# Hybrid transformer layer: causal attention, depthwise convolution branch and squared-ReLU MLP

A Trainium2 kernel in Tile, and a series of changes to it. Each change is traced through the code, then its result is given.

The kernel normalises and transposes `x`, then projects it with `w_in` into gated convolution inputs and q, k and v. Each fp32 matrix product is formed on TensorE as three float32r matmuls of high and low parts, with weights streamed through four "raw" slots and split into three "wh" and three "wl" slots (units 24 to 27 into the first "ffh" and "ffl" tiles instead). An event list sorted by place interleaves the causal attention of 8 heads by 4 query tiles with the value projection, the last convolution taps, the layer norm of the convolution branch and the partial sums of the output projection `y0` and `y1`. After that come the residual add, a second norm, four chunks of a squared-ReLU MLP and the final norm, whose result is sent to `out` by DMA. Data dependences and slot releases order the engines; within a tag, tiles take slots in the order of their first writes.

## The inputs

The reference program's inputs, by name, type and shape:

~~~text
x: float32 [1, 512, 1024]
g_mix_norm: float32 [1, 1024]
w_in: float32 [1, 1024, 2560]
b_glu: float32 [1, 1024]
w_dw: float32 [1, 31, 1, 512]
b_dw: float32 [1, 512]
g_conv_ln: float32 [1, 512]
b_conv_ln: float32 [1, 512]
w_out: float32 [1, 1024, 1024]
g_mlp_norm: float32 [1, 1024]
w_mlp_in: float32 [1, 1024, 4096]
w_mlp_out: float32 [1, 4096, 1024]
g_final: float32 [1024]
~~~

## The kernel

This version passes the check below.

~~~python
from collections import deque
from contextlib import ExitStack
import numpy as np
import concourse.bass as bass
import concourse.tile as tile
from concourse import mybir
from concourse._compat import with_exitstack
F32 = mybir.dt.float32
FR = mybir.dt.float32r
AF = mybir.ActivationFunctionType
OP = mybir.AluOpType
AX = mybir.AxisListType
P = 128
D = 1024
S = 512
NT = S // P
KD = D // P
AW = 512
CW = 512
NH = 8
HD = 64
HALF = 8
DFF = 4096
TAPS = 31
EPS = 1e-6
MASKED = -(2.0 ** 127)
POOL_BLOCKS = (0, 2)
CHUNK = 8
LAG = 3
PSTEP = 384
PCOLS = 1664
WARM = 24
C_BG = 0
C_BDW = 8
C_GLN = 12
C_BLN = 16
C_WDW = 20
C_COS = C_WDW + 4 * TAPS
C_SIN = C_COS + NT * HALF
C_G = C_SIN + NT * HALF
C_END = C_G + KD
@with_exitstack
def hybrid_layer(ctx: ExitStack, tc: tile.TileContext, x, pack, w_in, w_out, g_mlp, w1, w2, g_fin, out):
    nc = tc.nc
    perm = ctx.enter_context(tc.tile_pool(name="perm", bufs=1))
    psum = ctx.enter_context(tc.tile_pool(name="psum", bufs=8, space=bass.MemoryType.PSUM))
    ctx.enter_context(tc.manual_schedule())
    def acc(name):
        return psum.tile([P, 512], F32, tag="ps", name=name)
    def bank(name):
        return psum.tile([P, 512], F32, tag="ps", name=name)
    def f32(ap):
        return ap.bitcast(F32)
    def stat(name):
        return perm.tile([P, 1], F32, tag="st", name=name, bufs=32)
    def colblock(w, c):
        return w[:, c * P:(c + 1) * P].rearrange("(a p) b -> p a b", p=P)
    def rowpair(w, k, c0):
        return w[k * P:(k + 2) * P, c0:c0 + 512].rearrange("(a p) b -> p a b", p=P)
    srcs = []
    for i in range(4):
        srcs += [colblock(w_in, 16 + i), colblock(w_in, 12 + i)]
    for w in range(3):
        srcs += [rowpair(w_in, k, w * AW) for k in range(0, KD, 2)]
    for k0 in (0, 4):
        for hf in range(2):
            srcs += [rowpair(w_out, k, hf * 512) for k in (k0, k0 + 2)]
    for c in range(DFF // P // CHUNK):
        srcs += [colblock(w1, c * CHUNK + b) for b in range(CHUNK)]
        for hf in range(2):
            srcs += [rowpair(w2, c * CHUNK + k, hf * 512) for k in range(0, CHUNK, 2)]
    raws, parts = {}, {}
    RAW, SPL = 4, 3
    def load_unit():
        n = len(raws)
        if n < len(srcs):
            raw = perm.tile([P, 1024], F32, tag="raw", name=f"raw{n}", bufs=RAW)
            nc.sync.dma_start(raw.rearrange("p (a b) -> p a b", a=srcs[n].shape[1]), srcs[n])
            raws[n] = raw
    def split_unit(hi_eng=None):
        n = len(parts)
        if n < len(srcs):
            hi = perm.tile([P, 1024], FR, tag="wh", name=f"wh{n}", bufs=SPL)
            lo = perm.tile([P, 1024], FR, tag="wl", name=f"wl{n}", bufs=SPL)
            if hi_eng is nc.vector:
                nc.vector.tensor_copy(hi, raws[n])
            else:
                nc.scalar.copy(hi, raws[n])
            nc.vector.tensor_sub(lo, raws[n], f32(hi))
            a = srcs[n].shape[1]
            parts[n] = (hi.rearrange("p (a b) -> p a b", a=a), lo.rearrange("p (a b) -> p a b", a=a))
            load_unit()
    def resident_unit(hi, lo):
        n = len(parts)
        raw = raws[n].rearrange("p (a b) -> p a b", a=srcs[n].shape[1])
        nc.scalar.copy(hi, raw)
        nc.vector.tensor_sub(lo, raw, f32(hi))
        parts[n] = None
        nunit[0] += 1
        load_unit()
    nunit = [0]
    def unit(ahead=2):
        n = nunit[0]
        nunit[0] += 1
        while len(parts) < min(n + 1 + ahead, len(srcs)):
            split_unit()
        return parts[n]
    bgq = {"dve": deque(), "pool": deque()}
    credit = {"dve": 0.0, "pool": 0.0}
    share = {"dve": 0.6, "pool": 0.97}
    def background(us):
        for e, q in bgq.items():
            credit[e] += us * share[e]
            while q and credit[e] >= q[0][0]:
                cost, fn = q.popleft()
                credit[e] -= cost
                fn()
            if not q:
                credit[e] = min(credit[e], 0.0)
    def mm3(ps, sh, sl, mh, ml, first, last):
        nc.tensor.matmul(ps, sh, mh, start=first, stop=False)
        nc.tensor.matmul(ps, sh, ml, start=False, stop=False)
        nc.tensor.matmul(ps, sl, mh, start=False, stop=last)
        background(3 * mh.shape[-1] / 2400)
    xt = [perm.tile([P, D], F32, tag="x", name=f"x{t}", bufs=NT) for t in range(NT)]
    pk = perm.tile([P, C_END], F32, name="pk")
    for t in range(2):
        nc.sync.dma_start(xt[t], x[t * P:(t + 1) * P, :])
    nc.sync.dma_start(pk, pack)
    load_unit()
    load_unit()
    for t in range(2, NT):
        nc.sync.dma_start(xt[t], x[t * P:(t + 1) * P, :])
    load_unit()
    load_unit()
    mhalf = perm.tile([P, 1], F32, name="mhalf")
    nc.gpsimd.memset(mhalf, -0.5)
    ident = perm.tile([P, P], F32, name="ident")
    nc.gpsimd.memset(ident, 1.0)
    nc.gpsimd.affine_select(ident, ident, pattern=[[-1, P]], base=0, channel_multiplier=1,
                            compare_op=OP.is_equal, fill=0.0)
    warm = bank("warm")
    for _ in range(WARM):
        nc.tensor.transpose(warm[:, 0:P], ident, ident)
    identr = perm.tile([P, P], FR, name="identr")
    nc.vector.tensor_copy(identr, ident)
    maskf = perm.tile([P, P], F32, name="maskf")
    nc.gpsimd.memset(maskf, 0.0)
    nc.gpsimd.affine_select(maskf, maskf, pattern=[[-1, P]], base=0, channel_multiplier=1,
                            compare_op=OP.is_ge, fill=MASKED)
    maskr = perm.tile([P, P], FR, name="maskr")
    nc.vector.tensor_copy(maskr, maskf)
    def rsqrt_of(ssq, scale, add, name):
        ms = stat(f"ms_{name}")
        nc.gpsimd.tensor_scalar(ms, ssq, scale, add, op0=OP.mult, op1=OP.add)
        r = stat(f"r_{name}")
        nc.gpsimd.tensor_tensor(r, ms, mhalf, op=OP.pow)
        return r
    phA = ExitStack()
    pa = phA.enter_context(tc.tile_pool(name="pa", bufs=1))
    xh = perm.tile([P, KD, S], FR, tag="xh", name="xh")
    xl = perm.tile([P, KD, S], FR, tag="xl", name="xl")
    def norm1(t):
        xn = pa.tile([P, D], F32, tag="ptah", name=f"xn{t}", bufs=2)
        ssq = stat(f"ssq{t}")
        nc.scalar.activation(xn, xt[t], AF.Square, accum_out=ssq)
        r = rsqrt_of(ssq, 1.0 / D, EPS, f"n1{t}")
        nc.vector.tensor_scalar(xn, xt[t], r, None, op0=OP.mult)
        return xn
    KORD = (0, 2, 4, 6, 1, 3, 5, 7)
    def transpose_half(xns, hf):
        banks = [acc(f"tx{hf}{b}") for b in range(4)]
        for s in range(2):
            for c in KORD:
                nc.tensor.transpose(banks[c // 2][:, (c % 2) * 256 + s * P:(c % 2) * 256 + (s + 1) * P],
                                    xns[s][:, c * P:(c + 1) * P], ident)
        for c in KORD:
            tp = banks[c // 2][:, (c % 2) * 256:(c % 2 + 1) * 256]
            g = pk[:, C_G + c:C_G + c + 1]
            h, l = xh[:, c, hf * 256:(hf + 1) * 256], xl[:, c, hf * 256:(hf + 1) * 256]
            nc.scalar.activation(h, tp, AF.Copy, scale=g)
            nc.vector.scalar_tensor_tensor(l, tp, g, f32(h), op0=OP.mult, op1=OP.subtract)
    def block(ps, w, mh, ml, cols=slice(0, S)):
        for n, k in enumerate(KORD):
            mm3(ps[:, cols], w[0][:, k], w[1][:, k], mh[:, k, cols], ml[:, k, cols], n == 0, n == KD - 1)
    H0, H1 = slice(0, S // 2), slice(S // 2, S)
    xns = [norm1(0), norm1(1)]
    split_unit()
    transpose_half(xns, 0)
    split_unit()
    xns = [norm1(2), norm1(3)]
    hins, accs = {}, {}
    def wtap(i, j):
        c = C_WDW + i * TAPS + j
        return pk[:, c:c + 1]
    def conv_dve(i, j):
        if j == 0:
            nc.vector.tensor_scalar(accs[i], hins[i][:, 0:S], wtap(i, 0), pk[:, C_BDW + i:C_BDW + i + 1],
                                    op0=OP.mult, op1=OP.add)
        else:
            nc.vector.scalar_tensor_tensor(accs[i], hins[i][:, j:j + S], wtap(i, j), accs[i],
                                           op0=OP.mult, op1=OP.add)
    def conv_pool(i, j):
        if j == 0:
            nc.gpsimd.tensor_scalar(accs[i], hins[i][:, 0:S], wtap(i, 0), pk[:, C_BDW + i:C_BDW + i + 1],
                                    op0=OP.mult, op1=OP.add)
        else:
            tmp = pa.tile([P, S], F32, tag="ctmp", name=f"ct{i}_{j}", bufs=3)
            nc.scalar.activation(tmp, hins[i][:, j:j + S], AF.Copy, scale=wtap(i, j))
            nc.gpsimd.tensor_tensor(accs[i], accs[i], tmp, op=OP.add)
    def glu(i, zg, za):
        sg = pa.tile([P, S], F32, tag="sg", name=f"sg{i}", bufs=1)
        nc.scalar.activation(sg, zg, AF.Sigmoid, bias=pk[:, C_BG + 4 + i:C_BG + 5 + i])
        hin = pa.tile([P, TAPS - 1 + S], F32, tag="hin", name=f"hin{i}", bufs=4)
        nc.gpsimd.memset(hin[:, 0:TAPS - 1], 0.0)
        nc.vector.scalar_tensor_tensor(hin[:, TAPS - 1:], za, pk[:, C_BG + i:C_BG + i + 1], sg,
                                       op0=OP.add, op1=OP.mult)
        hins[i] = hin
        accs[i] = pa.tile([P, S], F32, tag="acc", name=f"acc{i}", bufs=4)
        e, fn, cost = ("pool", conv_pool, 1.33) if i in POOL_BLOCKS else ("dve", conv_dve, 0.67)
        for j in range(TAPS):
            bgq[e].append((cost, lambda i=i, j=j: fn(i, j)))
    z = [bank(f"u{n}") for n in range(3)]
    w = [unit(0), unit(1)]
    block(z[0], w[0], xh, xl, H0)
    block(z[1], w[1], xh, xl, H0)
    transpose_half(xns, 1)
    w.append(unit(0))
    block(z[2], w[2], xh, xl, H0)
    for n in range(3):
        block(z[n], w[n], xh, xl, H1)
        if n == 1:
            glu(0, z[0], z[1])
            split_unit()
    for n in range(3, 8):
        zn = bank(f"u{n}")
        block(zn, unit(), xh, xl)
        z.append(zn)
        if n % 2:
            glu(n // 2, z[n - 1], z[n])
    qTh = pa.tile([P, 4, S], FR, name="qTh")
    qTl = pa.tile([P, 4, S], FR, name="qTl")
    kTh = pa.tile([P, 4, S], FR, name="kTh")
    kTl = pa.tile([P, 4, S], FR, name="kTl")
    vh = pa.tile([P, NT, AW], FR, name="vh")
    vl = pa.tile([P, NT, AW], FR, name="vl")
    def kmajor(banks, mh, ml, k, w, kk, first, last):
        for t in range(NT):
            ts = slice(t * P, (t + 1) * P)
            mm3(banks[t], mh[:, k, ts], ml[:, k, ts], w[0][:, kk], w[1][:, kk], first, last)
    def rope(nm, t, ps):
        qf = pa.tile([P, AW], F32, tag="pr", name=f"{nm}f{t}", bufs=LAG + 1)
        nc.scalar.activation(qf, ps, AF.Copy, scale=HD ** -0.5 if nm == "q" else 1.0)
        qv = qf.rearrange("p (h d) -> p h d", h=NH)
        cos = pk[:, C_COS + t * HALF:C_COS + (t + 1) * HALF].unsqueeze(1).to_broadcast([P, NH, HALF])
        sin = pk[:, C_SIN + t * HALF:C_SIN + (t + 1) * HALF].unsqueeze(1).to_broadcast([P, NH, HALF])
        rt = pa.tile([P, 4, NH, HALF], F32, tag="rope", name=f"rp{nm}{t}", bufs=1)
        x1, x2 = qv[:, :, 0:HALF], qv[:, :, HALF:2 * HALF]
        nc.vector.tensor_tensor(rt[:, 0], x1, cos, op=OP.mult)
        nc.vector.tensor_tensor(rt[:, 1], x2, sin, op=OP.mult)
        nc.vector.tensor_tensor(rt[:, 2], x2, cos, op=OP.mult)
        nc.vector.tensor_tensor(rt[:, 3], x1, sin, op=OP.mult)
        nc.vector.tensor_tensor(x1, rt[:, 0], rt[:, 1], op=OP.subtract)
        nc.vector.tensor_tensor(x2, rt[:, 2], rt[:, 3], op=OP.add)
        return qf
    def rope_transpose(nm, t, qf):
        tp = bank(f"tp{nm}{t}")
        for p in range(4):
            nc.tensor.transpose(tp[:, p * P:(p + 1) * P], qf[:, p * P:(p + 1) * P], ident)
        h, l = (qTh, qTl) if nm == "q" else (kTh, kTl)
        tv = tp.rearrange("p (a b) -> p a b", a=4)
        hs, ls = h[:, :, t * P:(t + 1) * P], l[:, :, t * P:(t + 1) * P]
        nc.scalar.copy(hs, tv)
        nc.vector.tensor_sub(ls, tv, f32(hs))
    def project(nm, late):
        banks = [acc(f"{nm}{t}") for t in range(NT)]
        for kp in range(0, KD, 2):
            w = unit()
            for kk in range(2):
                kmajor(banks, xh, xl, kp + kk, w, kk, kp + kk == 0, kp + kk == KD - 1)
                if late:
                    late.popleft()()
        return banks
    def roped(nm, banks):
        qfs = [rope(nm, t, banks[t]) for t in range(NT)]
        return deque(lambda t=t: rope_transpose(nm, t, qfs[t]) for t in range(NT))
    share["dve"] = 0.7
    qb = project("q", deque())
    share["dve"] = 0.42
    kb = project("k", roped("q", qb))
    late = roped("k", kb)
    share["dve"] = 0.2
    vb = [acc(f"v{t}") for t in range(NT)]
    for kp in range(0, KD, 2):
        w = unit(1) if kp < 2 else None
        for kk in range(2):
            k = kp + kk
            if kp < 2:
                kmajor(vb, xh, xl, k, w, kk, k == 0, False)
                late.popleft()()
                late.popleft()()
    slots = [(h, qt) for h in range(NH) for qt in range(NT)]
    scored, probs, pT, tps = {}, {}, {}, {}
    def scores(h, qt):
        p, r0 = h // 2, (h % 2) * HD
        rows = slice(r0, r0 + HD)
        n = (qt + 1) * P
        qs = slice(qt * P, (qt + 1) * P)
        sp = bank(f"s{h}{qt}")
        qh, ql = qTh[rows, p, qs], qTl[rows, p, qs]
        kh, kl = kTh[rows, p, 0:n], kTl[rows, p, 0:n]
        nc.tensor.matmul(sp[:, 0:n], qh, kh, start=True, stop=False)
        nc.tensor.matmul(sp[:, 0:n], qh, kl, start=False, stop=False)
        nc.tensor.matmul(sp[:, 0:n], ql, kh, start=False, stop=False)
        nc.tensor.matmul(sp[:, qs], identr, maskr, start=False, stop=True)
        nm = stat(f"nm{h}{qt}")
        scored[h, qt] = sp, nm
    def row_max(h, qt):
        n = (qt + 1) * P
        sp, nm = scored[h, qt]
        nc.vector.tensor_reduce(nm, sp[:, 0:n], AX.X, OP.max, negate=True)
    def exponentials(h, qt):
        n = (qt + 1) * P
        sp, nm = scored.pop((h, qt))
        pr = pa.tile([P, S], F32, tag="pr", name=f"pr{h}{qt}", bufs=LAG + 1)
        sm = stat(f"sm{h}{qt}")
        nc.scalar.activation(pr[:, 0:n], sp[:, 0:n], AF.Exp, bias=nm, accum_out=sm)
        probs[h, qt] = pr, sm
    def normalise(h, qt):
        n = (qt + 1) * P
        pr, sm = probs[h, qt]
        rs = stat(f"rs{h}{qt}")
        nc.vector.reciprocal(rs, sm)
        nc.gpsimd.tensor_scalar(pr[:, 0:n], pr[:, 0:n], rs, 1.0, op0=OP.mult, op1=OP.mult)
    def prob_transpose(h, qt):
        pr, _ = probs.pop((h, qt))
        tp = bank(f"pt{h}{qt}")
        for j in range(qt + 1):
            nc.tensor.transpose(tp[:, j * P:(j + 1) * P], pr[:, j * P:(j + 1) * P], ident)
        tps[h, qt] = tp
    def key_tiles(pt, qt):
        back = 256 if qt == 3 else 0
        c0 = qt * P - back
        v = pt[:, c0:c0 + PSTEP * (qt + 1)].rearrange("p (a b) -> p a b", b=PSTEP)
        return v[:, :, back:back + P]
    def prob_high(h, qt):
        tp = tps[h, qt]
        if qt == 0:
            pT[h] = [pa.tile([P, PCOLS], FR, tag="ptah", name=f"ph{h}", bufs=2),
                     pa.tile([P, PCOLS], FR, tag="ptal", name=f"pl{h}", bufs=2)]
        nc.scalar.copy(key_tiles(pT[h][0], qt), tp[:, 0:(qt + 1) * P].rearrange("p (a b) -> p a b", b=P))
    def prob_low(h, qt):
        ph, pl = pT[h]
        tv = tps.pop((h, qt))[:, 0:(qt + 1) * P].rearrange("p (a b) -> p a b", b=P)
        nc.vector.tensor_sub(key_tiles(pl, qt), tv, f32(key_tiles(ph, qt)))
    mix, outs = {}, {}
    def values(h):
        p = h // 2
        ph, pl = pT.pop(h)
        op = bank(f"o{h}")
        outs[h] = op
        cs = slice(p * P, (p + 1) * P)
        for j in range(NT):
            q0 = j * P
            seen = slice(PSTEP * j + q0, PSTEP * j + S)
            mm3(op[:, q0:], vh[:, j, cs], vl[:, j, cs], ph[:, seen], pl[:, seen], j == 0, j == NT - 1)
    def mix_high(h):
        rows = slice((h % 2) * HD, (h % 2 + 1) * HD)
        nc.scalar.copy(mix["h"][rows, h // 2], outs[h][rows])
    def mix_low(h):
        p, rows = h // 2, slice((h % 2) * HD, (h % 2 + 1) * HD)
        op = outs.pop(h)
        nc.vector.tensor_sub(mix["l"][rows, p], op[rows], f32(mix["h"][rows, p]))
    ys = {}
    cps, cbs, lnr, yT = {}, {}, {}, {}
    def ln_transpose(t):
        cps[t] = acc(f"cp{t}")
        for i in range(4):
            nc.tensor.transpose(cps[t][:, i * P:(i + 1) * P], accs[i][:, t * P:(t + 1) * P], ident)
    def ln_stats(t):
        st = perm.tile([P, 6], F32, tag="bn", name=f"bn{t}", bufs=2)
        nc.vector.bn_stats(st, cps[t])
        mv = perm.tile([P, 2], F32, tag="mv", name=f"mv{t}", bufs=2)
        nc.vector.bn_aggr(mv, st)
        lnr[t] = mv, rsqrt_of(mv[:, 1:2], 1.0, EPS, f"ln{t}")
    def ln_scale(t):
        mv, r = lnr.pop(t)
        ys[t] = pa.tile([P, CW], F32, tag="hin", name=f"y{t}", bufs=4)
        nc.vector.tensor_scalar(ys[t], cps.pop(t), mv[:, 0:1], r, op0=OP.subtract, op1=OP.mult)
    def ln_back(i):
        cbs[i] = bank(f"cb{i}")
        for t in range(NT):
            nc.tensor.transpose(cbs[i][:, t * P:(t + 1) * P], ys[t][:, i * P:(i + 1) * P], ident)
    def ln_store(i):
        yT[i] = pa.tile([P, S], F32, tag="acc", name=f"yT{i}", bufs=4)
        nc.scalar.copy(yT[i], cbs.pop(i))
    def swish(i):
        nc.scalar.activation(yT[i], yT[i], AF.Silu, bias=pk[:, C_BLN + i:C_BLN + i + 1],
                             scale=pk[:, C_GLN + i:C_GLN + i + 1])
        nc.vector.tensor_copy(mix["h"][:, 4 + i], yT[i])
        nc.vector.tensor_sub(mix["l"][:, 4 + i], yT[i], f32(mix["h"][:, 4 + i]))
    events = []
    def at(place, fn, *args):
        events.append((place, len(events), fn, args))
    U = {}
    def take(n):
        U[n] = unit(0)
    def vmm(k, t):
        w, ts = U[17 + (k - 2) // 2], slice(t * P, (t + 1) * P)
        mm3(vb[t], xh[:, k, ts], xl[:, k, ts], w[0][:, k % 2], w[1][:, k % 2], False, k == KD - 1)
    def v_store(t):
        nc.scalar.copy(vh[:, t], vb[t])
        nc.vector.tensor_sub(vl[:, t], vb[t], f32(vh[:, t]))
    def mix_tiles():
        mix["h"] = perm.tile([P, KD, S], FR, tag="xh", name="mixh")
        mix["l"] = perm.tile([P, KD, S], FR, tag="xl", name="mixl")
    y0, y1 = {}, {}
    def omm(y, t, k, w, kk):
        if t not in y:
            y[t] = acc(f"y0{t}") if y is y0 else bank(f"y1{t}")
        ts = slice(t * P, (t + 1) * P)
        mm3(y[t], mix["h"][:, k, ts], mix["l"][:, k, ts], U[w][0][:, kk], U[w][1][:, kk], k == 0, False)
    def tap(e):
        if bgq[e]:
            bgq[e].popleft()[1]()
    NS = len(slots)
    for i, s in enumerate(slots):
        at(i, scores, *s)
        at(i + 0.2, row_max, *s)
        at(i + 0.6, exponentials, *s)
        at(i + 1.25, normalise, *s)
        at(i + LAG + 0.15, prob_transpose, *s)
        at(i + LAG + 0.4, prob_high, *s)
        at(i + LAG + 0.55, prob_low, *s)
    at(0, take, 17)
    at(0.7, split_unit)
    at(0.7, take, 18)
    at(3.2, split_unit)
    at(3.2, take, 19)
    for j in range(24):
        at(0.3 + j / 3, vmm, 2 + j // 4, j % 4)
    share["dve"] = share["pool"] = 0.0
    for i in range(10):
        at(i + 0.7, tap, "dve")
        at(i + 0.3, tap, "pool")
    at(7.9, mix_tiles)
    for t in range(NT):
        at(8.1 + 0.4 * t, v_store, t)
    for n, place in ((20, 5.7), (21, 18.7), (22, 22.7), (23, 30.5)):
        at(place, split_unit)
        at(place, take, n)
    for j in range(4):
        at(10.4 + 1.5 * j, ln_transpose, j)
        at(10.7 + 1.5 * j, ln_stats, j)
        at(11.5 + 1.5 * j, ln_scale, j)
        at(18.3 + j, ln_back, j)
        at(18.8 + j, ln_store, j)
    for h in range(NH):
        p = max(10.2, 4 * h + 8.3)
        at(p, values, h)
        at(p + 0.9, mix_high, h)
        at(p + 1.1, mix_low, h)
    for k in range(3):
        for j, d in enumerate((0.4, 1.7, 3.4)):
            at(8 * k + 14 + d, omm, y0, j, k, 20 + k // 2, k % 2)
    for k, place in enumerate((28.6, 29.4, 33.5)):
        at(place, omm, y0, 3, k, 20 + k // 2, k % 2)
    for t, place in enumerate((34.5, 35.5, 37, 38)):
        for k in range(3):
            at(place + 0.2 * k, omm, y1, t, k, 22 + k // 2, k % 2)
    for i in range(4):
        at(34.5 + i / 2, swish, i)
    for t in range(NT):
        at(39 + t / 4, omm, y0, t, 3, 21, 1)
        at(40 + t / 4, omm, y1, t, 3, 23, 1)
    events.sort(key=lambda e: e[:2])
    for _, _, fn, args in events:
        fn(*args)
    phA.close()
    pm = ctx.enter_context(tc.tile_pool(name="pm", bufs=1, reuse_waits="tile"))
    gml = perm.tile([P, D], F32, tag="gbc", name="gmlpbc", bufs=1)
    nc.scalar.dma_start(gml, bass.AP(tensor=g_mlp.tensor, offset=g_mlp.offset, ap=[[0, P], [1, D]]))
    c0 = {}
    def half_ssq(t, name):
        hn = pm.tile([P, D], F32, tag="ostage", name=f"{name}{t}", bufs=2)
        ssq = stat(f"ssq0{name}{t}")
        nc.scalar.activation(hn[:, 0:512], xt[t][:, 0:512], AF.Square, accum_out=ssq)
        c0[t] = stat(f"c0{name}{t}")
        nc.gpsimd.tensor_scalar(c0[t], ssq, 1.0 / D, EPS, op0=OP.mult, op1=OP.add)
    def norm(t, g, name, done=None):
        hn = pm.tile([P, D], F32, tag="ostage", name=f"{name}n{t}", bufs=2)
        ssq = stat(f"ssq1{name}{t}")
        nc.scalar.activation(hn[:, 512:], xt[t][:, 512:], AF.Square, accum_out=ssq)
        r = rsqrt_of(ssq, 1.0 / D, c0[t], f"{name}{t}")
        for hf in range(2):
            cols = slice(hf * 512, (hf + 1) * 512)
            nc.vector.scalar_tensor_tensor(hn[:, cols], xt[t][:, cols], r, g[:, cols], op0=OP.mult, op1=OP.mult)
            if done:
                done(hn, t, cols)
        return hn
    ff = {}
    def ff_tiles(c):
        ff["h"] = pm.tile([P, CHUNK, S], FR, tag="ffh", name=f"ffh{c}")
        ff["l"] = pm.tile([P, CHUNK, S], FR, tag="ffl", name=f"ffl{c}")
    hTh = pm.tile([P, KD, S], FR, name="hTh")
    hTl = pm.tile([P, KD, S], FR, name="hTl")
    ff_tiles("w")
    for n in range(0, CHUNK, 2):
        resident_unit(ff["h"][:, n:n + 2], ff["l"][:, n:n + 2])
    def transpose_tile(t, src):
        for b in range(2):
            tp = acc(f"th{t}{b}")
            for j in range(4):
                c = 4 * b + j
                nc.tensor.transpose(tp[:, j * P:(j + 1) * P], src[:, c * P:(c + 1) * P], ident)
            h = hTh[:, 4 * b:4 * b + 4, t * P:(t + 1) * P]
            l = hTl[:, 4 * b:4 * b + 4, t * P:(t + 1) * P]
            tv = tp.rearrange("p (a b) -> p a b", a=4)
            nc.scalar.copy(h, tv)
            nc.vector.tensor_sub(l, tv, f32(h))
    hns = []
    for t in range(NT):
        for hf, ps in ((0, y0[t]), (1, y1[t])):
            cols = slice(hf * 512, (hf + 1) * 512)
            for k in range(4, KD):
                j = hf * 4 + k - 4
                ts = slice(t * P, (t + 1) * P)
                mm3(ps, mix["h"][:, k, ts], mix["l"][:, k, ts], ff["h"][:, j], ff["l"][:, j], False, k == KD - 1)
                if t and hf == 1 and k == 6:
                    transpose_tile(t - 1, hns[t - 1])
            if hf == 0 and t < 3:
                split_unit()
            nc.vector.tensor_add(xt[t][:, cols], xt[t][:, cols], ps)
            if hf == 0:
                half_ssq(t, "h")
        hns.append(norm(t, gml, "h"))
    NCH = DFF // P // CHUNK
    def relu_square(c, b, ps):
        rl = pm.tile([P, S], F32, tag="rl", name=f"rl{c}_{b}", bufs=2)
        nc.scalar.activation(rl, ps, AF.Relu)
        sq = pm.tile([P, S], F32, tag="sq", name=f"sq{c}_{b}", bufs=2)
        nc.vector.tensor_mul(sq, rl, rl)
        nc.scalar.copy(ff["h"][:, b], sq)
        nc.vector.tensor_sub(ff["l"][:, b], sq, f32(ff["h"][:, b]))
    def store(ot, t, cols):
        nc.sync.dma_start(out[t * P:(t + 1) * P, cols], ot[:, cols])
    gfi = None
    for c in range(NCH):
        ff_tiles(c)
        b0 = 0
        if c == 0:
            w = [unit(0) for n in range(3)]
            z = [bank(f"ff0_{n}") for n in range(3)]
            for n in range(3):
                block(z[n], w[n], hTh, hTl, H0)
            transpose_tile(3, hns[3])
            for n in range(3):
                block(z[n], w[n], hTh, hTl, H1)
                relu_square(c, n, z[n])
                if n < 2:
                    split_unit()
            b0 = 3
            gfi = perm.tile([P, D], F32, tag="gbc", name="gfinbc", bufs=1)
            nc.scalar.dma_start(gfi, bass.AP(tensor=g_fin.tensor, offset=g_fin.offset, ap=[[0, P], [1, D]]))
        for b in range(b0, CHUNK):
            ps = bank(f"ff{c}_{b}")
            block(ps, unit(), hTh, hTl)
            relu_square(c, b, ps)
        def zmm(ps, k, t, w, first, last):
            ts = slice(t * P, (t + 1) * P)
            mm3(ps, ff["h"][:, k, ts], ff["l"][:, k, ts], w[0][:, k % 2], w[1][:, k % 2], first, last)
        for hf in range(2):
            cols = slice(hf * 512, (hf + 1) * 512)
            banks = [acc(f"z{c}{hf}{t}") for t in range(NT)]
            final = c == NCH - 1 and hf == 1
            tail = CHUNK - 4 if final else CHUNK
            for kp in range(0, tail, 2):
                w = unit()
                for k in (kp, kp + 1):
                    for t in range(NT):
                        zmm(banks[t], k, t, w, k == 0, k == CHUNK - 1)
            if not final:
                for t in range(NT):
                    nc.vector.tensor_add(xt[t][:, cols], xt[t][:, cols], banks[t])
                    if c == NCH - 1:
                        half_ssq(t, "f")
                continue
            w = [unit(0), unit(1)]
            for t in range(NT):
                for k in range(tail, CHUNK):
                    zmm(banks[t], k, t, w[(k - tail) // 2], False, k == CHUNK - 1)
                nc.vector.tensor_add(xt[t][:, cols], xt[t][:, cols], banks[t])
                norm(t, gfi, "f", store)
def _rope_tables():
    inv = np.float32(500000.0) ** (-np.arange(HALF, dtype=np.float32) * np.float32(2.0) / np.float32(2 * HALF))
    ang = np.arange(S, dtype=np.float32)[:, None] * inv.astype(np.float32)[None, :]
    return np.cos(ang).astype(np.float32), np.sin(ang).astype(np.float32)
def kernel(x, g_mix_norm, w_in, b_glu, w_dw, b_dw, g_conv_ln, b_conv_ln, w_out, g_mlp_norm, w_mlp_in,
           w_mlp_out, g_final):
    import concourse.bacc as bacc
    from concourse.bass_utils import run_bass_kernel_spmd
    def arr(a):
        return np.ascontiguousarray(np.asarray(a))
    pack = np.empty((P, C_END), np.float32)
    pack[:, C_BG:C_BG + 8] = arr(b_glu).reshape(8, P).T
    pack[:, C_BDW:C_BDW + 4] = arr(b_dw).reshape(4, P).T
    pack[:, C_GLN:C_GLN + 4] = arr(g_conv_ln).reshape(4, P).T
    pack[:, C_BLN:C_BLN + 4] = arr(b_conv_ln).reshape(4, P).T
    pack[:, C_WDW:C_COS] = arr(w_dw).reshape(TAPS, 4, P).transpose(2, 1, 0).reshape(P, 4 * TAPS)
    cos, sin = _rope_tables()
    pack[:, C_COS:C_SIN] = cos.reshape(NT, P, HALF).transpose(1, 0, 2).reshape(P, NT * HALF)
    pack[:, C_SIN:C_G] = sin.reshape(NT, P, HALF).transpose(1, 0, 2).reshape(P, NT * HALF)
    pack[:, C_G:C_END] = arr(g_mix_norm).reshape(KD, P).T
    arrays = {
        "x": arr(x).reshape(S, D),
        "pack": pack,
        "w_in": arr(w_in).reshape(D, -1),
        "w_out": arr(w_out).reshape(D, D),
        "g_mlp": arr(g_mlp_norm).reshape(1, D),
        "w1": arr(w_mlp_in).reshape(D, DFF),
        "w2": arr(w_mlp_out).reshape(DFF, D),
        "g_fin": arr(g_final).reshape(1, D),
    }
    nc = bacc.Bacc("TRN2", target_bir_lowering=False, num_devices=1)
    args = [nc.dram_tensor(n, a.shape, F32, kind="ExternalInput").ap() for n, a in arrays.items()]
    args.append(nc.dram_tensor("out", (S, D), F32, kind="ExternalOutput").ap())
    with tile.TileContext(nc) as tc:
        hybrid_layer(tc, *args)
    r = run_bass_kernel_spmd(nc, [arrays], core_ids=[0])
    return r.results[0]["out"].reshape(1, S, D)
~~~

## The check

Each version is built for the chip and then run in the instruction-level simulator with its race detector on. The run must end, and the outputs must be finite and agree with the reference within bounds. A version can fail by a data race (a PSUM bank conflict among them), a semaphore race, a deadlock, NaN or inf, wrong values, a read of memory that it has not written, or a refusal by the build. The simulator fills memory that was never written with NaN and refuses most reads of bytes that still belong to an earlier tile. Tile gives a tile its slot at its first write; tiles of one tag take their slots in the order in which the code first writes them, while other ready work may be reordered; a deadlock over slots is found when the kernel is built.

## Change 1, to the kernel above

~~~diff
--- before.py
+++ after.py
@@ -43,10 +43,10 @@
 def hybrid_layer(ctx: ExitStack, tc: tile.TileContext, x, pack, w_in, w_out, g_mlp, w1, w2, g_fin, out):
     nc = tc.nc
     perm = ctx.enter_context(tc.tile_pool(name="perm", bufs=1))
-    psum = ctx.enter_context(tc.tile_pool(name="psum", bufs=8, space=bass.MemoryType.PSUM))
+    psum = ctx.enter_context(tc.tile_pool(name="psum", bufs=4, space=bass.MemoryType.PSUM))
     ctx.enter_context(tc.manual_schedule())
     def acc(name):
-        return psum.tile([P, 512], F32, tag="ps", name=name)
+        return psum.tile([P, 512], F32, tag="acc", name=name)
     def bank(name):
         return psum.tile([P, 512], F32, tag="ps", name=name)
     def f32(ap):
@@ -446,25 +446,23 @@
     at(7.9, mix_tiles)
     for t in range(NT):
         at(8.1 + 0.4 * t, v_store, t)
-    for n, place in ((20, 5.7), (21, 18.7), (22, 22.7), (23, 30.5)):
+    for n, place in ((20, 5.7), (21, 8.7), (22, 10.7), (23, 29.5)):
         at(place, split_unit)
         at(place, take, n)
     for j in range(4):
-        at(10.4 + 1.5 * j, ln_transpose, j)
-        at(10.7 + 1.5 * j, ln_stats, j)
-        at(11.5 + 1.5 * j, ln_scale, j)
-        at(18.3 + j, ln_back, j)
-        at(18.8 + j, ln_store, j)
+        at(9.8 + j, ln_transpose, j)
+        at(10.1 + j, ln_stats, j)
+        at(11 + j, ln_scale, j)
+        at(14.3 + j, ln_back, j)
+        at(14.8 + j, ln_store, j)
     for h in range(NH):
         p = max(10.2, 4 * h + 8.3)
         at(p, values, h)
         at(p + 0.9, mix_high, h)
         at(p + 1.1, mix_low, h)
     for k in range(3):
-        for j, d in enumerate((0.4, 1.7, 3.4)):
+        for j, d in enumerate((0.4, 1.4, 2.7, 3.4)):
             at(8 * k + 14 + d, omm, y0, j, k, 20 + k // 2, k % 2)
-    for k, place in enumerate((28.6, 29.4, 33.5)):
-        at(place, omm, y0, 3, k, 20 + k // 2, k % 2)
     for t, place in enumerate((34.5, 35.5, 37, 38)):
         for k in range(3):
             at(place + 0.2 * k, omm, y1, t, k, 22 + k // 2, k % 2)
~~~

The change splits the PSUM tiles into two four-slot tags, "acc" and "ps", moves the layer-norm events and three weight splits, and gives all four y0 tiles the same spacing. Two things are to be checked: whether unit 23 takes its wh and wl slots only after the last omm read of U[20], and whether four "ps" slots suffice where scores, prob_transpose, values and ln_back overlap.

`omm(y0, ...)` reads `U[20]` for k = 0 and 1 at `8 * k + 14 + d`. The largest `d`, 3.4, puts the last such read at 25.4, and unit 23 is split at 29.5. With three slots each in "wh" and "wl", unit 23 needs the pair of unit 20, which is free by then. Unit 21 at 8.7 follows the last `vmm` read of `U[18]` at 5.3, and unit 22 at 10.7 follows that of `U[19]` at 7.97.

A score tile lives from i to i + 0.6, a `prob_transpose` tile from i + 3.15 to i + 3.55. At 16.3 score 16, transpose 13, `cbs[2]` and `outs[2]` make four. At 17.3 score 17, transpose 14, `outs[2]` (read until 17.4) and `cbs[3]` make four, `cbs[2]` having been read at 16.8. At 37 `y1[0]`, `y1[1]`, `outs[7]` and `y1[2]` make four, and `outs[7]` is read out at 37.4, before `y1[3]` at 38. Every first write finds a slot.

Each convolution queue enters the events with 8 taps and has ten `tap` events, the last at 9.7, before `ln_transpose` at 9.8.

Verdict: it passes the check.

Result: the version passed the check.

## Change 2, on top of change 1

~~~diff
--- before.py
+++ after.py
@@ -43,10 +43,10 @@
 def hybrid_layer(ctx: ExitStack, tc: tile.TileContext, x, pack, w_in, w_out, g_mlp, w1, w2, g_fin, out):
     nc = tc.nc
     perm = ctx.enter_context(tc.tile_pool(name="perm", bufs=1))
-    psum = ctx.enter_context(tc.tile_pool(name="psum", bufs=4, space=bass.MemoryType.PSUM))
+    psum = ctx.enter_context(tc.tile_pool(name="psum", bufs=8, space=bass.MemoryType.PSUM))
     ctx.enter_context(tc.manual_schedule())
     def acc(name):
-        return psum.tile([P, 512], F32, tag="acc", name=name)
+        return psum.tile([P, 512], F32, tag="ps", name=name)
     def bank(name):
         return psum.tile([P, 512], F32, tag="ps", name=name)
     def f32(ap):
@@ -107,7 +107,7 @@
         return parts[n]
     bgq = {"dve": deque(), "pool": deque()}
     credit = {"dve": 0.0, "pool": 0.0}
-    share = {"dve": 0.6, "pool": 0.97}
+    share = {"dve": 0.6, "pool": 1.0}
     def background(us):
         for e, q in bgq.items():
             credit[e] += us * share[e]
@@ -217,7 +217,7 @@
                                        op0=OP.add, op1=OP.mult)
         hins[i] = hin
         accs[i] = pa.tile([P, S], F32, tag="acc", name=f"acc{i}", bufs=4)
-        e, fn, cost = ("pool", conv_pool, 1.33) if i in POOL_BLOCKS else ("dve", conv_dve, 0.67)
+        e, fn, cost = ("pool", conv_pool, 1.36) if i in POOL_BLOCKS else ("dve", conv_dve, 0.67)
         for j in range(TAPS):
             bgq[e].append((cost, lambda i=i, j=j: fn(i, j)))
     z = [bank(f"u{n}") for n in range(3)]
@@ -284,12 +284,9 @@
     def roped(nm, banks):
         qfs = [rope(nm, t, banks[t]) for t in range(NT)]
         return deque(lambda t=t: rope_transpose(nm, t, qfs[t]) for t in range(NT))
-    share["dve"] = 0.7
     qb = project("q", deque())
-    share["dve"] = 0.42
     kb = project("k", roped("q", qb))
     late = roped("k", kb)
-    share["dve"] = 0.2
     vb = [acc(f"v{t}") for t in range(NT)]
     for kp in range(0, KD, 2):
         w = unit(1) if kp < 2 else None
@@ -374,7 +371,7 @@
     ys = {}
     cps, cbs, lnr, yT = {}, {}, {}, {}
     def ln_transpose(t):
-        cps[t] = acc(f"cp{t}")
+        cps[t] = bank(f"cp{t}")
         for i in range(4):
             nc.tensor.transpose(cps[t][:, i * P:(i + 1) * P], accs[i][:, t * P:(t + 1) * P], ident)
     def ln_stats(t):
@@ -420,9 +417,9 @@
             y[t] = acc(f"y0{t}") if y is y0 else bank(f"y1{t}")
         ts = slice(t * P, (t + 1) * P)
         mm3(y[t], mix["h"][:, k, ts], mix["l"][:, k, ts], U[w][0][:, kk], U[w][1][:, kk], k == 0, False)
-    def tap(e):
-        if bgq[e]:
-            bgq[e].popleft()[1]()
+    def rest_of_convolution():
+        while bgq["dve"] or bgq["pool"]:
+            background(1.0)
     NS = len(slots)
     for i, s in enumerate(slots):
         at(i, scores, *s)
@@ -439,10 +436,7 @@
     at(3.2, take, 19)
     for j in range(24):
         at(0.3 + j / 3, vmm, 2 + j // 4, j % 4)
-    share["dve"] = share["pool"] = 0.0
-    for i in range(10):
-        at(i + 0.7, tap, "dve")
-        at(i + 0.3, tap, "pool")
+    at(4, rest_of_convolution)
     at(7.9, mix_tiles)
     for t in range(NT):
         at(8.1 + 0.4 * t, v_store, t)
@@ -450,11 +444,11 @@
         at(place, split_unit)
         at(place, take, n)
     for j in range(4):
-        at(9.8 + j, ln_transpose, j)
-        at(10.1 + j, ln_stats, j)
-        at(11 + j, ln_scale, j)
-        at(14.3 + j, ln_back, j)
-        at(14.8 + j, ln_store, j)
+        at(8.4 + j, ln_transpose, j)
+        at(8.7 + j, ln_stats, j)
+        at(9.6 + j, ln_scale, j)
+        at(13.4 + j, ln_back, j)
+        at(13.9 + j, ln_store, j)
     for h in range(NH):
         p = max(10.2, 4 * h + 8.3)
         at(p, values, h)
~~~

The change returns PSUM to one eight-slot tag, drains the convolution queues in rest_of_convolution at place 4, adjusts their shares and costs, and moves the layer-norm events earlier. Two things are to be checked: whether every tap has updated accs before ln_transpose reads them, and whether eight "ps" slots cover y0, y1 and outs[7] where they are live together.

`glu` queues 31 taps per block, 62 in "dve" and 62 in "pool". `rest_of_convolution` at place 4 calls `background(1.0)` while either queue holds a tap, and the shares stay at 0.6 and 1.0, so each pass adds credit until both are empty. `ln_transpose(0)` stands at 8.4, after every write of `accs`. The last read of `accs` is at 11.4, and `yT[0]` takes a slot of their SBUF tag at 13.9.

`y0` holds four "ps" slots from 17.4 on. At 20.3 a score tile, a transpose tile and `outs[3]` raise this to seven. The last transpose tile is read at 34.55. `y1[0]` comes at 34.5, `y1[1]` at 35.5 and `outs[7]` at 36.3, and `y1[2]` at 37 makes 4 + 2 + 1 + 1 = 8. `mix_low(7)` at 37.4 reads `outs[7]` out, so `y1[3]` at 38 again makes 4 + 4 = 8.

In the loop over `t`, the first `transpose_tile` follows the adds of `y0[0]`, `y1[0]` and `y0[1]`. Three slots are free for its two tiles.

Verdict: it passes the check.

Result: the version passed the check.

## Change 3, on top of change 2

~~~diff
--- before.py
+++ after.py
@@ -43,10 +43,10 @@
 def hybrid_layer(ctx: ExitStack, tc: tile.TileContext, x, pack, w_in, w_out, g_mlp, w1, w2, g_fin, out):
     nc = tc.nc
     perm = ctx.enter_context(tc.tile_pool(name="perm", bufs=1))
-    psum = ctx.enter_context(tc.tile_pool(name="psum", bufs=8, space=bass.MemoryType.PSUM))
+    psum = ctx.enter_context(tc.tile_pool(name="psum", bufs=4, space=bass.MemoryType.PSUM))
     ctx.enter_context(tc.manual_schedule())
     def acc(name):
-        return psum.tile([P, 512], F32, tag="ps", name=name)
+        return psum.tile([P, 512], F32, tag="acc", name=name)
     def bank(name):
         return psum.tile([P, 512], F32, tag="ps", name=name)
     def f32(ap):
@@ -455,8 +455,10 @@
         at(p + 0.9, mix_high, h)
         at(p + 1.1, mix_low, h)
     for k in range(3):
-        for j, d in enumerate((0.4, 1.4, 2.7, 3.4)):
+        for j, d in enumerate((0.4, 1.7, 3.4)):
             at(8 * k + 14 + d, omm, y0, j, k, 20 + k // 2, k % 2)
+    for k, place in enumerate((28.6, 29.4, 33.5)):
+        at(place, omm, y0, 3, k, 20 + k // 2, k % 2)
     for t, place in enumerate((34.5, 35.5, 37, 38)):
         for k in range(3):
             at(place + 0.2 * k, omm, y1, t, k, 22 + k // 2, k % 2)
@@ -479,7 +481,7 @@
         nc.scalar.activation(hn[:, 0:512], xt[t][:, 0:512], AF.Square, accum_out=ssq)
         c0[t] = stat(f"c0{name}{t}")
         nc.gpsimd.tensor_scalar(c0[t], ssq, 1.0 / D, EPS, op0=OP.mult, op1=OP.add)
-    def norm(t, g, name, done=None):
+    def norm(t, g, name, meanwhile=None, done=None):
         hn = pm.tile([P, D], F32, tag="ostage", name=f"{name}n{t}", bufs=2)
         ssq = stat(f"ssq1{name}{t}")
         nc.scalar.activation(hn[:, 512:], xt[t][:, 512:], AF.Square, accum_out=ssq)
~~~

The change splits PSUM into four-slot tags "acc" and "ps", gives y0[3] separate later omm places, and adds a meanwhile parameter to norm ahead of done. Two things are to be checked: whether the "ps" slot awaited by cps[2] is released without PE work queued behind it, and whether each final norm call runs store for both column halves of out.

At 10.4 `ln_transpose(2)` writes `cps[2]` while score 10, transpose 7, `cps[1]` and `outs[0]` fill the four "ps" slots. Transpose 7 is released by `prob_high` on ScalarE and `prob_low` on VectorE. Both read `prob_transpose` of 10.15, which is ahead of `ln_transpose(2)` on TensorE, and `ln_stats(2)` is coded only at 10.7. The wait ends without later TensorE work, so this place holds.

`def norm(t, g, name, meanwhile=None, done=None):` now has `meanwhile` fourth. The final loop calls `norm(t, gfi, "f", store)`, so `store` binds to `meanwhile` and `done` stays None. The body tests `if done:` in each of the two passes over `hf`; the test is false, and `meanwhile` is not used in the body.

The DMA `nc.sync.dma_start(out[t * P:(t + 1) * P, cols], ot[:, cols])` sits inside `store`. Four tiles by two halves should issue it eight times; it is issued 0 times. The normalised `hn` stays in SBUF, and all 512 rows of `out` remain unwritten memory, which the simulator holds as NaN.

Verdict: it produces NaN or inf.

Result: the version produced NaN or inf.

~~~text
output 0 (1, 512, 1024): relative error nan (under 2e-2 is asked for); farthest at (0, 0, 0): nan for -22.903287887573242; 524288 of 524288 elements are not finite
~~~
